# A change to a kernel

A Trainium2 kernel in Tile for eight cores. Each change is traced through the code before it is run; then its result is given, and at the end why.

## The inputs

From the reference program:

~~~python
D_MODEL = 1024
BATCH = 1
SEQ = 256
DEPTH = 2
MLSTM_HEADS = 4
MLSTM_QK_DIM = 128
MLSTM_V_DIM = 256
MLSTM_CHUNK = 64
CONV_K = 4
SB_HEADS = 16
SB_HEAD_DIM = D_MODEL // SB_HEADS
Q_BLOCK = 128
N_EXPERTS = 64
TOP_K = 8
N_GROUPS = 8
TOPK_GROUPS = 4
EXPERT_FF = 128
SHARED_FF = 256
ROUTED_SCALE = 2.5
EPS = 1e-6
MLSTM_QK = MLSTM_HEADS * MLSTM_QK_DIM
MLSTM_V = MLSTM_HEADS * MLSTM_V_DIM
SB_WIDTH = SB_HEADS * SB_HEAD_DIM
IN_WIDTH = 2 * MLSTM_QK + 2 * MLSTM_V + 2 * MLSTM_HEADS + 3 * SB_WIDTH + 2 * D_MODEL
kernel_name = 'hybrid_mlstm_stickbreak_moe'
_drawn_inputs = setup_float32
def setup_float32(seed: int = 0) -> dict:
    key = jax.random.key(0)
    ks = jax.random.split(key, 24)
    nrm = lambda k, shape, sc: jax.random.normal(k, shape, jnp.float32) * sc
    E, F, FS = N_EXPERTS, EXPERT_FF, SHARED_FF
    return {
        'x': nrm(ks[0], (BATCH, SEQ, D_MODEL), 1.0),
        'c': nrm(ks[1], (BATCH, D_MODEL), 1.0),
        'ada_w': nrm(ks[2], (DEPTH, D_MODEL, 6 * D_MODEL), 0.5 * D_MODEL ** -0.5),
        'ada_b': nrm(ks[3], (DEPTH, 6 * D_MODEL), 0.02),
        'norm1_w': 1.0 + nrm(ks[4], (DEPTH, D_MODEL), 0.05),
        'w_in': nrm(ks[5], (DEPTH, D_MODEL, IN_WIDTH), D_MODEL ** -0.5),
        'conv_w': nrm(ks[6], (DEPTH, CONV_K, 2 * MLSTM_QK), CONV_K ** -0.5),
        'conv_b': nrm(ks[7], (DEPTH, 2 * MLSTM_QK), 0.02),
        'm_igate_b': nrm(ks[8], (DEPTH, MLSTM_HEADS), 0.1),
        'm_fgate_b': 3.0 + nrm(ks[9], (DEPTH, MLSTM_HEADS), 0.5),
        'm_norm_w': 1.0 + nrm(ks[10], (DEPTH, MLSTM_V), 0.05),
        'w_proj_a': nrm(ks[11], (DEPTH, MLSTM_V, D_MODEL), MLSTM_V ** -0.5),
        'w_proj_b': nrm(ks[12], (DEPTH, SB_WIDTH, D_MODEL), SB_WIDTH ** -0.5),
        'w_out': nrm(ks[13], (DEPTH, D_MODEL, D_MODEL), D_MODEL ** -0.5),
        'norm2_w': 1.0 + nrm(ks[14], (DEPTH, D_MODEL), 0.05),
        'router_w': nrm(ks[15], (DEPTH, D_MODEL, E), D_MODEL ** -0.5),
        'router_b': nrm(ks[16], (DEPTH, E), 0.01),
        'w_gate': nrm(ks[17], (DEPTH, E, D_MODEL, F), D_MODEL ** -0.5),
        'w_up': nrm(ks[18], (DEPTH, E, D_MODEL, F), D_MODEL ** -0.5),
        'w_down': nrm(ks[19], (DEPTH, E, F, D_MODEL), F ** -0.5),
        'sh_gate': nrm(ks[20], (DEPTH, D_MODEL, FS), D_MODEL ** -0.5),
        'sh_up': nrm(ks[21], (DEPTH, D_MODEL, FS), D_MODEL ** -0.5),
        'sh_down': nrm(ks[22], (DEPTH, FS, D_MODEL), FS ** -0.5),
        'final_norm_w': 1.0 + nrm(ks[23], (D_MODEL,), 0.05),
    }
def setup_float32(seed=0):
    import zlib
    import numpy as np
    out = dict(_drawn_inputs(seed))
    spreads = {}
    factors = {'conv_b': 4.56, 'm_igate_b': 64.0}
    for name, (base, spread) in spreads.items():
        noise = np.random.default_rng([zlib.crc32(name.encode()), seed]).standard_normal(out[name].shape)
        drawn = base * np.exp(spread * noise) if base else spread * noise
        out[name] = __import__('jax').numpy.asarray(drawn.astype(out[name].dtype))
    for name, factor in factors.items():
        out[name] = (out[name] * factor).astype(out[name].dtype)
    return out
def setup_inputs():
    return {k: jnp.asarray(v).astype(jnp.bfloat16) for k, v in setup_float32(0).items()}
~~~

## The kernel

This version passes the check below. Parts that the changes do not touch are left out, as marked.

~~~python
from concourse import mybir
import concourse.bass as bass
F32 = mybir.dt.float32
BF = mybir.dt.bfloat16
AF = mybir.ActivationFunctionType
ALU = mybir.AluOpType
W8 = ("core_a", "core_b", "hbm")
G = [list(range(8))]
EPS = 1e-6
NEG = -1e30
def input_shard_spec():
    return {
        "c": (None, W8),
        "ada_w": (None, W8, None),
        "w_proj_a": (None, None, W8),
        "w_proj_b": (None, None, W8),
        "w_out": (None, W8, None),
        "m_norm_w": (None, W8),
        "w_gate": (None, W8, None, None),
        "w_up": (None, W8, None, None),
        "w_down": (None, W8, None, None),
        "sh_gate": (None, None, W8),
# ... lines 23 to 25 left out
def kernel(tc, ins, outs):
    nc = tc.nc
    V, A, T, P = nc.vector, nc.scalar, nc.tensor, nc.gpsimd
    out = outs[0].ap()
    E = mybir.EngineType
    LNEXP = "natural_log_exp_and_others"
    SILU = "silu_and_others"
    pid = nc.partition_id()
    hd = pid // 2
    half = pid % 2
    def gate(load, on):
        tc.add_manual_dep(
            load.ins, on.ins.name,
            mybir.DependencyInfo(mybir.DependencyClass.Sync, mybir.DependencyReason.DATA),
            reason="bulk load window",
        )
# ... lines 42 to 46 left out
    ):
        wpool = tc.sbuf_pool(name="wts", bufs=1)
        wp = wpool.__enter__()
        def ps(shape, dt=F32, tag="ps"):
            return pp.tile(shape, dt, name="ps", tag=tag)
        def wk(name, shape, dt=F32, bufs=1, tag=None):
            return sp.tile(shape, dt, name=name, tag=tag or name, bufs=bufs)
        ada = [{}, {}]
        def load_ada(l, h):
            ada[l][h] = wp.tile([128, 2048], BF, name=f"ada{l}_{h}", tag=f"ada_{l * h}_{h}")
            return nc.sync.dma_start(out=ada[l][h][:], in_=ins["ada_w"][l, :, h * 2048 : (h + 1) * 2048])
        BLK = dict(q=0, k=512, v=1024, o=2048, sq=3080, sk=4104, sv=5128, ga=6152, gb=7176)
        win = [{}, {}]
        def load_win(l, nm):
            w = ins["w_in"]
            if nm == "if":
                t = wp.tile([128, 8, 8], BF, name="w_if", tag="w_if")
                src = w[l, :, 3072:3080]
            elif nm == "v":
                t = wp.tile([128, 8, 256], BF, name="w_v", tag="w_v")
                src = w[l, :, bass.ds(hd * 256 + BLK[nm], 256)]
            else:
                t = wp.tile([128, 8, 128], BF, name=f"w_{nm}", tag=f"w_{nm}")
                base = hd if nm in ("q", "k") else pid
                src = w[l, :, bass.ds(base * 128 + BLK[nm], 128)]
            win[l][nm] = t
            return nc.sync.dma_start(out=t[:], in_=src.rearrange("(p k) c -> p k c", k=8))
        proj = [{}, {}]
        def load_proj(l, nm):
            if nm == "w_out":
                t = wp.tile([128, 1024], BF, name="w_out", tag=f"w_out{l}")
                r = nc.sync.dma_start(out=t[:], in_=ins["w_out"][l])
            else:
                t = wp.tile([128, 8, 128], BF, name=nm, tag=f"{nm}{l}")
                r = nc.sync.dma_start(out=t[:], in_=ins[nm][l].rearrange("(r p) c -> p r c", p=128))
            proj[l][nm] = t
            return r
        moe = [{}, {}]
        def load_exp(l, e):
            g = wp.tile([128, 8, 128], BF, name="wg", tag="wg", bufs=9)
            u = wp.tile([128, 8, 128], BF, name="wu", tag="wu", bufs=9)
            d = wp.tile([128, 1024], BF, name="wd", tag="wd", bufs=9)
            r = nc.sync.dma_start(out=g[:], in_=ins["w_gate"][l, e].rearrange("(p k) c -> p k c", k=8))
            nc.sync.dma_start(out=u[:], in_=ins["w_up"][l, e].rearrange("(p k) c -> p k c", k=8))
            nc.sync.dma_start(out=d[:], in_=ins["w_down"][l, e])
            moe[l][e] = (g, u, d)
            return r
        shd_t = cp.tile([128, 2, 1024], BF, name="shd_t")
        shw = [None, None]
        def load_shared(l):
            t = wp.tile([128, 8, 64], BF, name="shgu", tag=f"shgu{l}")
            r = nc.sync.dma_start(out=t[:, :, 0:32], in_=ins["sh_gate"][l].rearrange("(p k) c -> p k c", k=8))
            nc.sync.dma_start(out=t[:, :, 32:64], in_=ins["sh_up"][l].rearrange("(p k) c -> p k c", k=8))
            nc.sync.dma_start(out=shd_t[0:32, l, :], in_=ins["sh_down"][l])
            shw[l] = t
            return r
        A.preload_act_table_set(LNEXP)
        c_sb = cp.tile([128, 1], BF, name="c_sb")
        load_ada(0, 0)
        nc.scalar.dma_start(out=c_sb[:], in_=ins["c"][:, :].rearrange("o p -> p o"))
        x_nat = wp.tile([128, 2, 1024], BF, name="x_nat", tag="ada_1_1")
        nc.sync.dma_start(out=x_nat[:], in_=ins["x"][0].rearrange("(i t) d -> t i d", t=128))
        nw = cp.tile([128, 5, 8], BF, name="nw")
        nc.sync.dma_start(out=nw[:, 0:2, :], in_=ins["norm1_w"][:, :].rearrange("l (p r) -> p l r", r=8))
        adab = cp.tile([128, 12, 8], BF, name="adab")
# ... lines 112 to 115 left out
        x_own = cp.tile([32, 1024], BF, name="x_own")
        fz = cp.tile([128, 512], BF, name="fz")
        V.memset(fz[:], 0.5)
        def fill(n):
            if n:
                pf = ps([128, 512])
                for _ in range(n):
                    T.matmul(pf[:], lhsT=fz[:, 0:128], rhs=fz[:], start=True, stop=True)
        epst = cp.tile([128, 1], F32, name="epst")
        V.memset(epst[:], EPS)
        identf = cp.tile([128, 128], F32, name="identf")
# ... lines 127 to 131 left out
        ident = cp.tile([128, 128], BF, name="ident")
        V.tensor_copy(ident[:], identf[:])
        rows = cp.tile([32, 128], BF, name="rows")
        V.memset(rows[:], 0.0)
        mdiag = cp.tile([128, 256], F32, name="mdiag")
        V.memset(mdiag[:], 0.0)
        ntri = cp.tile([128, 128], F32, name="ntri")
        V.memset(ntri[:], -1.0)
        sel = cp.tile([8, 8, 128], BF, name="sel")
        V.memset(sel[:].rearrange("p a b -> p (a b)"), 1.0)
        triu = cp.tile([128, 128], F32, name="triu")
# ... lines 143 to 147 left out
        mneg = cp.tile([128, 128], BF, name="mneg")
# ... lines 149 to 165 left out
        skz = [cp.tile([128, 256], BF, name=f"skz{i}") for i in range(2)]
        svz = [cp.tile([128, 2, 128], BF, name=f"svz{i}") for i in range(2)]
# ... lines 168 to 170 left out
        shid = cp.tile([128, 256], BF, name="shid")
        P.memset(shid[:], 0.0)
        qk_pad = cp.tile([128, 2, 260], BF, name="qk_pad")
        P.memset(qk_pad[:].rearrange("p a b -> p (a b)"), 0.0)
        cf = cp.tile([128, 4], F32, name="cf")
# ... lines 176 to 179 left out
        chl = cp.tile([128, 2], BF, name="chl")
        V.tensor_copy(chl[:, 0:1], cf[:, 2:3])
        V.tensor_tensor(chl[:, 1:2], cf[:, 2:3], chl[:, 0:1], op=ALU.subtract)
        oinv = cp.tile([128, 128], BF, name="oinv")
        nones = cp.tile([128, 128], F32, name="nones")
        ones = cp.tile([128, 128], F32, name="ones")
        onesb = cp.tile([128, 1], BF, name="onesb")
        zrow = cp.tile([128, 256], F32, name="zrow")
        V.memset(oinv[:], 1.0 / 1024.0)
        V.memset(nones[:], -1.0)
        V.memset(ones[:], 1.0)
        V.memset(onesb[:], 1.0)
        V.memset(zrow[:], 0.0)
        V.memset(shd_t[:].rearrange("p a b -> p (a b)"), 0.0)
        def mod_mm(pst, idx, l, j, b):
            a = ada[l][j // 2]
            v = a[:, (j % 2) * 1024 : (j % 2) * 1024 + 1024].rearrange("k (p r) -> k r p", r=8)
            T.matmul(pst[:, idx, :], lhsT=v[:, b, :], rhs=chl[:], start=True, stop=True)
        fill(9)
        pm0 = ps([128, 16, 2])
        for j in (0, 1):
            for b in range(8):
                mod_mm(pm0, j * 8 + b, 0, j, b)
        m0 = cp.tile([128, 16], F32, name="m0")
        g_m0 = V.tensor_reduce(m0[:], pm0[:], axis=mybir.AxisListType.X, op=ALU.add)
        m0all = cp.tile([128, 8, 16], F32, name="m0all")
        with tc.collective(replica_groups=G, shared_outs=[m0all[:]], sems=1) as cc:
            (rs,) = cc.sems
            inc = cc.remote_dma_broadcast_einops(m0all[:], m0[:], remote_sem=rs, repeat="R p f -> S p R f")
            cc.wait_inc(rs, inc, acquire=[m0all[:]])
        gate(load_win(0, "sk"), g_m0)
        load_win(0, "if")
        cw, cb = ins["conv_w"], ins["conv_b"]
        for qk in range(2):
            off = qk * 512 + hd * 128
            nc.sync.dma_start(
                out=rows[qk * 10 : qk * 10 + 8, :],
                in_=cw[:, :, bass.ds(off, 128)].rearrange("l j c -> (l j) c"),
            )
            nc.sync.dma_start(out=rows[qk * 10 + 8 : qk * 10 + 10, :], in_=cb[:, bass.ds(off, 128)])
        nc.sync.dma_start(out=rows[20:22, :], in_=ins["m_norm_w"][:, :])
        ifb = cp.tile([128, 2, 8], BF, name="ifb")
        nc.sync.dma_start(
            out=ifb[:, 0, :], in_=ins["m_fgate_b"][:, :].rearrange("l h -> (l h)").partition_broadcast(128)
        )
        nc.sync.dma_start(
            out=ifb[:, 1, :], in_=ins["m_igate_b"][:, :].rearrange("l h -> (l h)").partition_broadcast(128)
        )
        for nm in ("q", "k", "v", "sv", "o", "ga", "gb"):
            load_win(0, nm)
        nc.sync.dma_start(out=x_own[:], in_=ins["x"][0, bass.ds(pid * 32, 32), :])
        load_ada(0, 1)
        load_ada(0, 2)
        nc.sync.dma_start(out=nw[:, 2:4, :], in_=ins["norm2_w"][:, :].rearrange("l (p r) -> p l r", r=8))
        nc.sync.dma_start(out=nw[:, 4, :], in_=ins["final_norm_w"].ap().rearrange("(p r) -> p r", r=8))
        rb = cp.tile([32, 2, 64], BF, name="rb")
        nc.sync.dma_start(
            out=rb[:].rearrange("p l e -> p (l e)"),
            in_=ins["router_b"][:, :].rearrange("l e -> (l e)").partition_broadcast(32),
        )
        rw = cp.tile([128, 2, 512], BF, name="rw")
        for l in range(2):
            nc.sync.dma_start(out=rw[:, l, :], in_=ins["router_w"][l].rearrange("(p s) e -> p (s e)", s=8))
        for nm in ("w_proj_b", "w_proj_a", "w_out"):
            load_proj(0, nm)
        load_shared(0)
        load_ada(1, 0)
        load_ada(1, 1)
        load_ada(1, 2)
        h1T = wk("h1T", [128, 256, 8], BF)
        ssq = cp.tile([128, 2], F32, name="ssq")
        rs0 = cp.tile([128, 2], F32, name="rs0")
        dg = cp.tile([128, 2, 2, 128], BF, name="dg")
        dgf = cp.tile([128, 2, 128], F32, name="dgf")
        for i in range(2):
            junk = wk("junk", [128, 1024], BF)
            A.activation(junk[:], x_nat[:, i, :], AF.Square, accum_out=ssq[:, i : i + 1])
        A.activation(rs0[:], ssq[:], AF.Ln, scale=1.0 / 1024, bias=epst[:])
        A.activation(rs0[:], rs0[:], AF.Exp, scale=-0.5)
        for i in range(2):
            V.tensor_scalar(dgf[:, i, :], identf[:], rs0[:, i : i + 1], None, op0=ALU.mult)
            V.tensor_copy(dg[:, i, 0, :], dgf[:, i, :])
            V.tensor_tensor(dg[:, i, 1, :], dgf[:, i, :], dg[:, i, 0, :], op=ALU.subtract)
        pxbs = []
        for bb in range(4):
            pxb = ps([128, 2, 256])
            for b2 in range(2):
                b = bb * 2 + b2
                for i in range(2):
                    xv = x_nat[:, i, :].rearrange("t (p r) -> t r p", r=8)[:, b, :]
                    o = pxb[:, b2, i * 128 : (i + 1) * 128]
                    T.matmul(o, lhsT=xv, rhs=dg[:, i, 0, :], start=True, stop=False)
                    T.matmul(o, lhsT=xv, rhs=dg[:, i, 1, :], start=False, stop=True)
            pxbs.append(pxb)
        nwf = cp.tile([128, 5, 8], F32, name="nwf")
        V.tensor_copy(nwf[:, 0:2], nw[:, 0:2])
        mod0 = cp.tile([128, 2, 8], F32, name="mod0")
# ... lines 277 to 281 left out
        ws0 = cp.tile([128, 8], F32, name="ws0")
# ... lines 283 to 293 left out
        cols = cp.tile([128, 32], F32, name="cols")
        ncb = cp.tile([128, 32], F32, name="ncb")
        cdiag = cp.tile([128, 2, 2, 4, 128], BF, name="cdiag")
        ifbo = cp.tile([128, 2, 2], F32, name="ifbo")
        rwf = cp.tile([128, 2, 8, 64], F32, name="rwf")
        rbf = cp.tile([32, 2, 64], F32, name="rbf")
        def build_cdiag(l):
            for qk in range(2):
                for j in range(4):
                    ci = qk * 10 + l * 4 + j
                    V.tensor_scalar(cdiag[:, l, qk, j, :], ident[:], cols[:, ci : ci + 1], None, op0=ALU.mult)
        def early_params():
            V.tensor_copy(
                ifbo[:],
                ifb[:].rearrange("p f (l h) -> p f l h", l=2)[:, :, :, bass.ds(hd, 1)].rearrange(
                    "p f l h -> p f (l h)"
                ),
            )
        def conv_params():
            pcol = ps([128, 32], BF)
            T.transpose(pcol[:], rows[:], ident[0:32, 0:32])
            V.tensor_copy(cols[:], pcol[:])
            V.tensor_scalar(ncb[:], cols[:], -1.0, None, op0=ALU.mult)
            build_cdiag(0)
        def late_params():
            V.tensor_copy(nwf[:, 2:5], nw[:, 2:5])
            V.tensor_copy(rwf[:].rearrange("p l s e -> p (l s e)"), rw[:].rearrange("p l f -> p (l f)"))
            V.tensor_copy(rbf[:], rb[:])
        early_params()
        conv_params()
        modo = cp.tile([128, 12, 8], F32, name="modo")
        def mods_mm(pm1, ljs, lo, hi):
            for i, (l, j) in enumerate(ljs):
                for b in range(8):
                    if lo <= i * 8 + b < hi:
                        mod_mm(pm1, i * 8 + b, l, j, b)
        def mods_send(pm1, n, tagn):
            m1 = cp.tile([128, 8 * n], F32, name="m1" + tagn)
            V.tensor_reduce(m1[:], pm1[:], axis=mybir.AxisListType.X, op=ALU.add)
            m1all = wk("m1all", [128, 8, 48])[:, :, 0 : 8 * n]
            allgather(m1[:], m1all)
            return m1all
        ljs_a = [(0, j) for j in range(2, 6)]
        ljs_b = [(1, j) for j in range(6)]
        def rest_mods_fin(ljs, m1all):
            n = len(ljs)
            o = ljs[0][0] * 6 + ljs[0][1]
            dst = modo[:, o : o + n, :]
            V.tensor_reduce(
                dst.rearrange("p j b -> p (j b)"), m1all.rearrange("p r f -> p f r"),
                axis=mybir.AxisListType.X, op=ALU.add,
            )
            V.tensor_tensor(dst, dst, adab[:, o : o + n, :], op=ALU.add)
        ws = cp.tile([128, 4, 8], F32, name="ws")
        def make_ws(i, lj, nwi):
            V.scalar_tensor_tensor(
                ws[:, i, :], modo[:, lj, :], 1.0, nwf[:, nwi, :], op0=ALU.add, op1=ALU.mult
            )
        def exchange(src, dst, **kw):
            with tc.collective(replica_groups=G, shared_outs=[dst], sems=1) as cc:
                (rs,) = cc.sems
                inc = cc.remote_dma_broadcast_einops(dst, src, remote_sem=rs, **kw)
                cc.wait_inc(rs, inc, acquire=[dst])
        def allgather(src, dst, pat="R p f -> S p R f"):
            exchange(src, dst, repeat=pat)
        def alltoall(src, dst, pat="R p (S c) -> S p R c"):
            exchange(src, dst, rearrange=pat)
        S3 = [128, 32, 8]
        def tb(v):
            return v.unsqueeze(1).to_broadcast(S3)
        def square(xt):
            sq = wk("sqx", S3, BF)
            A.activation(sq[:], xt[:], AF.Square)
            return sq
        def norm_mod(pr, wv, sh):
            sq = square(pr)
            xw = wk("xw", S3)
            V.tensor_tensor(xw[:], pr[:], tb(wv), op=ALU.mult)
            fill(4)
            p2 = ps([128, 32])
            for s in range(8):
                T.matmul(p2[:], lhsT=oinv[:], rhs=sq[:, :, s], start=s == 0, stop=s == 7)
            rstd = wk("rstd", [128, 32])
            A.activation(rstd[:], p2[:], AF.Ln, bias=epst[:])
            A.activation(rstd[:], rstd[:], AF.Exp, scale=-0.5)
            xn = wk("xT", S3, bufs=2)
            A.copy(xn[:], pr[:])
            V.tensor_tensor(xw[:], xw[:], rstd[:].unsqueeze(2).to_broadcast(S3), op=ALU.mult)
            ho = wk("ho", S3, BF)
            g = V.tensor_tensor(ho[:], xw[:], tb(sh), op=ALU.add)
            return xw, ho, g, xn
        def evac(part, acc, i, gv):
            if i % 2:
                return V.tensor_tensor(
                    part[:, :, 2 * i : 2 * i + 2].rearrange("p t s -> p s t"), acc[i][:],
                    gv[:, 2 * i : 2 * i + 2].unsqueeze(2).to_broadcast([128, 2, 256]), op=ALU.mult,
                )
            for s in (2 * i, 2 * i + 1):
                g = A.activation(part[:, :, s], acc[i][:, s % 2, :], AF.Copy, scale=gv[:, s : s + 1])
            return g
        def reduce_into_x(xt, part, wait_work):
            rcv = wk("rcv", [128, 8, 256], BF)
            alltoall(part[:].rearrange("p t s -> p (t s)"), rcv[:])
            pr = ps(S3)
            prf = pr[:].rearrange("p t s -> p (t s)")
            T.matmul(prf, lhsT=identf[:], rhs=xt[:].rearrange("p t s -> p (t s)"), start=True, stop=False)
            wait_work()
            for r in range(8):
                T.matmul(prf, lhsT=ident[:], rhs=rcv[:, r, :], start=False, stop=r == 7)
            return pr
        def sig_ln_exp(e):
            V.tensor_scalar(e, e, 1e18, None, op0=ALU.min)
            A.activation(e, e, AF.Ln, bias=1.0)
            A.activation(e, e, AF.Exp, scale=-1.0)
        for l in range(2):
            w = win[l]
            def projT(dst, wt):
                for k in range(8):
                    r = T.matmul(dst, lhsT=wt[:, k, :], rhs=h1T[:, :, k], start=k == 0, stop=k == 7)
                return r
            def projN(dst, wt, tt):
                for k in range(8):
                    r = T.matmul(
                        dst, lhsT=h1T[:, tt * 128 : (tt + 1) * 128, k], rhs=wt[:, k, :], start=k == 0, stop=k == 7
                    )
                return r
            psq = ps([128, 256])
            projT(psq[:], w["sq"])
            sqT = wk("sqT", [128, 256], BF)
            A.mul(sqT[:], psq[:], 0.125)
            psk = ps([128, 256])
            projT(psk[:], w["sk"])
            wif2 = wk("wif2", [128, 8, 2], BF)
            for f in range(2):
                V.tensor_copy(wif2[:, :, f : f + 1], w["if"][:, :, bass.ds(hd + (4 if f == 0 else 0), 1)])
            V.tensor_copy(skz[0][0:64, :], psk[0:64, :])
            V.tensor_copy(skz[1][64:128, :], psk[64:128, :])
            pq = ps([128, 256])
            projT(pq[:], w["q"])
            V.tensor_copy(qk_pad[:, 0, 4:260], pq[:])
            pk = ps([128, 256])
            projT(pk[:], w["k"])
            A.copy(qk_pad[:, 1, 4:260], pk[:])
            ptiny = ps([128, 16])
            pfi = ptiny[:, 0:4].rearrange("p (a b) -> p a b", a=2)
            for tt in range(2):
                projN(pfi[:, tt, :], wif2, tt)
            fb = ifbo[:, 0, l : l + 1]
            ib = ifbo[:, 1, l : l + 1]
            fa = wk("fa", [128, 2])
            fm = wk("fm", [128, 2])
            A.activation(fa[:], pfi[:, :, 0], AF.Abs, bias=fb)
            A.activation(fa[:], fa[:], AF.Exp, scale=-1.0)
            A.activation(fa[:], fa[:], AF.Ln, bias=1.0)
            V.tensor_scalar(fm[:], pfi[:, :, 0], fb, 0.0, op0=ALU.add, op1=ALU.min)
            V.tensor_tensor(fm[:], fm[:], fa[:], op=ALU.subtract)
            zs = []
            for h in range(2):
                z = ps([128, 384])
                T.matmul(z[:, 0:256], lhsT=skz[h][:, 0:128], rhs=sqT[:], start=True, stop=False, skip_group_check=True)
                T.matmul(
                    z[:, 256:384], lhsT=skz[h][:, 128:256], rhs=sqT[:, 128:256], start=False, stop=False,
                    skip_group_check=True,
                )
                T.matmul(z[:, 0:128], lhsT=ident[:], rhs=mneg[:], start=False, stop=False, skip_group_check=True)
                T.matmul(z[:, 256:384], lhsT=ident[:], rhs=mneg[:], start=False, stop=True, skip_group_check=True)
                zs.append(z)
            spxs = []
            def softplus(h):
                ab = wk("ab", [128, 384], bufs=2)
                A.activation(ab[:], zs[h][:], AF.Abs)
                A.activation(ab[:], ab[:], AF.Exp, scale=-1.0)
                A.activation(ab[:], ab[:], AF.Ln, bias=1.0)
                spx = wk("spx", [128, 384], bufs=2)
                V.scalar_tensor_tensor(spx[:], zs[h][:], 0.0, ab[:], op0=ALU.max, op1=ALU.add)
                spxs.append(spx)
# ... lines 470 to 509 left out
            for qk in range(2):
                bi = qk * 10 + 8 + l
                A.activation(sg[:, qk, :], sg[:, qk, :], AF.Ln, bias=1.0)
                A.activation(sg[:, qk, :], sg[:, qk, :], AF.Exp, scale=-1.0)
                V.scalar_tensor_tensor(
                    qkT[:, qk, :], pcv[:, qk, :], cols[:, bi : bi + 1], sg[:, qk, :], op0=ALU.add, op1=ALU.mult
                )
            Dm = wk("Dm", [128, 384])
            A.activation(Dm[:, 0:256], nR[:, 0:256], AF.Exp, bias=ucl[:, 0:1])
            A.activation(Dm[:, 256:384], nR[:, 256:384], AF.Exp, bias=ucl[:, 1:2])
            psv = ps([128, 2, 128])
            for tt in range(2):
                projN(psv[:, tt, :], w["sv"], tt)
            V.tensor_copy(svz[0][:, :, 0:64], psv[:, :, 0:64])
            V.tensor_copy(svz[1][:, :, 64:128], psv[:, :, 64:128])
            atts = []
            for h in range(2):
                z, spx = zs[h], spxs[h]
                T.matmul(z[:, 0:256], lhsT=ntri[:], rhs=spx[:, 0:256], start=False, stop=False, skip_group_check=True)
                T.matmul(
                    z[:, 128:256], lhsT=nones[:], rhs=spx[:, 256:384], start=False, stop=False, skip_group_check=True
                )
                T.matmul(z[:, 256:384], lhsT=ntri[:], rhs=spx[:, 256:384], start=False, stop=True, skip_group_check=True)
                at = wk("at", [128, 384], BF, bufs=2)
                A.activation(at[:], z[:], AF.Exp)
                atts.append(at)
            psc = ps([128, 384])
            T.matmul(psc[:, 0:256], lhsT=qkT[:, 1, 0:128], rhs=qkT[:, 0, :], start=True, stop=True)
            T.matmul(psc[:, 256:384], lhsT=qkT[:, 1, 128:256], rhs=qkT[:, 0, 128:256], start=True, stop=True)
            Wm = wk("Wm", [128, 384], BF)
            V.scalar_tensor_tensor(Wm[:], psc[:], 128.0**-0.5, Dm[:], op0=ALU.mult, op1=ALU.mult)
            pR = ptiny[:, 6:8]
            for i in range(2):
                T.matmul(
                    pR[:, i : i + 1], lhsT=Rt[0:1, i * 128 : (i + 1) * 128], rhs=ones[0:1, 0:1], start=True, stop=True
                )
            eM = wk("eM", [128, 2])
            V.tensor_tensor(eM[:], pR, Bs[:], op=ALU.add)
            pso = ps([128, 2, 128])
            for tt in range(2):
                projN(pso[:, tt, :], w["o"], tt)
            sgo = wk("sgo", [128, 2, 128])
            A.activation(eM[:], eM[:], AF.Exp, scale=-1.0)
            A.activation(sgo[:], pso[:], AF.Exp, scale=-1.0)
            phs = ps([128, 256])
            for h in range(2):
                T.matmul(
                    phs[:], lhsT=svz[h][:, 0, :], rhs=atts[h][:, 0:256], start=h == 0, stop=False, skip_group_check=True
                )
                T.matmul(
                    phs[:, 128:256], lhsT=svz[h][:, 1, :], rhs=atts[h][:, 256:384], start=False, stop=h == 1,
                    skip_group_check=True,
                )
            hsT = wk("hsT", [128, 256], BF)
            A.copy(hsT[:], phs[:])
            hsA = wk("hsA", [128, 8, 256], BF)
            allgather(hsT[:], hsA[:])
            sig_ln_exp(sgo[:])
            pn = [ps([128, 256]) for _ in range(2)]
            pden = ptiny[:, 8:10]
            T.matmul(pden[:, 0:1], lhsT=Wm[:, 0:128], rhs=onesb[:], start=True, stop=True)
            T.matmul(pden[:, 1:2], lhsT=Wm[:, 128:256], rhs=onesb[:], start=True, stop=False)
            T.matmul(pden[:, 1:2], lhsT=Wm[:, 256:384], rhs=onesb[:], start=False, stop=True)
            T.matmul(pn[0][:], lhsT=Wm[:, 0:128], rhs=vt[:, 0, :], start=True, stop=True)
            T.matmul(pn[1][:], lhsT=Wm[:, 128:256], rhs=vt[:, 0, :], start=True, stop=False)
            T.matmul(pn[1][:], lhsT=Wm[:, 256:384], rhs=vt[:, 1, :], start=False, stop=True)
            ad = wk("ad", [128, 4])
            ss = wk("ss", [128, 2])
            A.activation(ad[:, 0:2], pden, AF.Abs)
            for tt in range(2):
                jk = wk("jk", [128, 256], BF, bufs=2)
                A.activation(jk[:], pn[tt][:], AF.Square, accum_out=ss[:, tt : tt + 1])
            V.tensor_tensor(ad[:, 0:2], ad[:, 0:2], eM[:], op=ALU.max)
            V.reciprocal(ad[:, 0:2], ad[:, 0:2])
            V.tensor_tensor(ad[:, 2:4], ad[:, 0:2], ad[:, 0:2], op=ALU.mult)
            V.tensor_tensor(ss[:], ss[:], ad[:, 2:4], op=ALU.mult)
            A.activation(ss[:], ss[:], AF.Ln, scale=1.0 / 256, bias=epst[:])
            A.activation(ss[:], ss[:], AF.Exp, scale=-0.5)
            hmw = wk("hmw", [128, 2, 128])
            for tt in range(2):
                V.tensor_tensor(hmw[:, tt, :], pn[tt][:, 0:128], sgo[:, tt, :], op=ALU.mult)
            V.tensor_tensor(ss[:], ss[:], ad[:, 0:2], op=ALU.mult)
            hmN = [wk(f"hmN{tt}", [128, 128], BF) for tt in range(2)]
            A.activation(hmN[0][:], hmw[:, 0, :], AF.Copy, scale=ss[:, 0:1])
            V.tensor_scalar(hmN[1][:], hmw[:, 1, :], ss[:, 1:2], None, op0=ALU.mult)
            pg = ps([128, 2, 256])
            projT(pg[:, 0, :], w["ga"])
            projT(pg[:, 1, :], w["gb"])
            phT = ps([128, 256], BF)
            for tt in (1, 0):
                T.transpose(phT[:, tt * 128 : (tt + 1) * 128], hmN[tt][:], ident[:])
            hmT = wk("hmT", [128, 256], BF)
            g_hm = V.tensor_scalar(hmT[:], phT[:], cols[:, 20 + l : 21 + l], None, op0=ALU.mult)
            hmA = wk("hmA", [128, 8, 256], BF)
            allgather(hmT[:], hmA[:])
            sgab = wk("sgab", [128, 2, 256])
            A.activation(sgab[:], pg[:], AF.Exp, scale=-1.0)
            sig_ln_exp(sgab[:])
            if l == 0:
                gate(load_exp(0, 0), g_hm)
                load_exp(0, 1)
                late_params()
                pm_a = ps([128, 32, 2])
                mods_mm(pm_a, ljs_a, 0, 32)
                m_a = mods_send(pm_a, 4, "a")
                xT = wk("xT", S3, bufs=2)
                px = ps(S3)
                for s in range(8):
# ... lines 618 to 627 left out
            for r in range(8):
                T.matmul(pa[:], lhsT=proj[l]["w_proj_a"][:, r, :], rhs=hmA[:, r, :], start=r == 0, stop=r == 7)
            ya = wk("ya", [128, 256])
            V.tensor_tensor(ya[:], pa[:], sgab[:, 0, :], op=ALU.mult)
            yT = wk("yT", [128, 256], BF)
            V.tensor_tensor(yT[:], ya[:], yb[:], op=ALU.add)
            acc = [ps([128, 2, 256]) for _ in range(4)]
            wo = proj[l]["w_out"][:].rearrange("k (p r) -> k r p", r=8)
            part = wk("part", [128, 256, 8], BF, tag="hsA")
            if l == 0:
                rest_mods_fin(ljs_a, m_a)
                make_ws(0, 4, 2)
            for s in range(8):
                T.matmul(acc[s // 2][:, s % 2, :], lhsT=wo[:, s, :], rhs=yT[:], start=True, stop=True)
                if s % 2:
                    g_ev = evac(part, acc, s // 2, modo[:, l * 6 + 2, :])
            gate(load_exp(l, 2 + l), g_ev)
            if l == 0:
                build_cdiag(1)
                A.copy(xT[:], px[:])
                pm_b = ps([128, 48, 2])
                def wait_work():
                    mods_mm(pm_b, ljs_b, 0, 24)
                    fill(5)
            else:
                def wait_work():
                    fill(9)
            pr = reduce_into_x(xT, part, wait_work)
            hf, ho, g_ho, xT = norm_mod(pr, ws[:, 2 * l, :], modo[:, l * 6 + 3, :])
            A.preload_act_table_set(SILU)
            h2T = wk("h2T", [128, 256, 8], BF)
            allgather(ho[:].rearrange("p t s -> p (t s)"), h2T[:].rearrange("p (r t) s -> p r (t s)", r=8))
            V.tensor_tensor(hf[:], hf[:], tb(modo[:, l * 6 + 3, :]), op=ALU.add)
            gate(load_exp(l, 3 + l), g_ho)
            if l == 0:
                mods_mm(pm_b, ljs_b, 24, 48)
            else:
                fill(6)
            plt = ps([32, 64])
            for s in range(8):
                T.matmul(plt[:], lhsT=hf[:, :, s], rhs=rwf[:, l, s, :], start=s == 0, stop=s == 7)
            hus = {}
            def gu(e):
                g_w, u_w, _ = moe[l][e]
                pgu = ps([128, 2, 256])
                for i, ww in enumerate((g_w, u_w)):
                    for k in range(8):
                        T.matmul(pgu[:, i, :], lhsT=ww[:, k, :], rhs=h2T[:, :, k], start=k == 0, stop=k == 7)
                sl_ = wk("silu", [128, 256], BF, bufs=3)
                A.activation(sl_[:], pgu[:, 0, :], AF.Silu)
                hu = wk("hu", [128, 256], BF, bufs=8)
                V.tensor_tensor(hu[:], sl_[:], pgu[:, 1, :], op=ALU.mult)
                hus[e] = hu
            def gush():
                psh = ps([64, 256])
                for k in range(8):
                    T.matmul(psh[:], lhsT=shw[l][:, k, :], rhs=h2T[:, :, k], start=k == 0, stop=k == 7)
                ssg = wk("ssg", [32, 256], BF)
                A.activation(ssg[:], psh[0:32, :], AF.Silu)
                V.tensor_tensor(shid[0:32, :], ssg[:], psh[32:64, :], op=ALU.mult)
# ... lines 688 to 736 left out
            gtT = wk("gtT", [64, 32], BF)
            g_gt = V.tensor_copy(gtT[:], pgt[:])
            gown = wk("gown", [8, 8, 32], BF)
            alltoall(gtT[:], gown[:], "R (S e) t -> S e R t")
            if l == 0:
                m_b = mods_send(pm_b, 6, "b")
            if l == 0:
                gate(load_exp(0, 4), g_gt)
                for e in (5, 6, 7):
                    load_exp(0, e)
                for nm in ("sq", "sk", "if", "q", "k", "v"):
                    load_win(1, nm)
            else:
                gate(load_exp(1, 5), g_gt)
                load_exp(1, 6)
                load_exp(1, 7)
            gush()
            gu(2)
            def down(hid, dview, acc, first):
                for s in range(8):
                    r = T.matmul(
                        acc[s // 2][:, s % 2, :], lhsT=dview[:, s, :], rhs=hid[:],
                        start=first and s % 2 == 0, stop=False, skip_group_check=True,
                    )
                return r
            def dexp(e):
                return down(hids[e], moe[l][e][2][:].rearrange("k (p r) -> k r p", r=8), acc, False)
# ... lines 764 to 781 left out
            if l == 0:
                rest_mods_fin(ljs_b, m_b)
                make_ws(1, 7, 1)
                make_ws(2, 10, 3)
            part = wk("part", [128, 256, 8], BF, tag="hsA")
            d7 = moe[l][7][2][:].rearrange("k (p r) -> k r p", r=8)
            dexp(6)
            for s in range(8):
                T.matmul(
                    acc[s // 2][:, s % 2, :], lhsT=d7[:, s, :], rhs=hids[7][:],
                    start=False, stop=s % 2 == 1, skip_group_check=True,
                )
                if s % 2:
                    g_ev = evac(part, acc, s // 2, modo[:, l * 6 + 5, :])
            if l == 0:
                gate(load_win(1, "sv"), g_ev)
            pr = reduce_into_x(xT, part, lambda: fill(9))
            if l == 0:
                _, ho, g_ho, xT = norm_mod(pr, ws[:, 1, :], modo[:, 6, :])
                h1T = wk("h1T", [128, 256, 8], BF)
                allgather(ho[:].rearrange("p t s -> p (t s)"), h1T[:].rearrange("p (r t) s -> p r (t s)", r=8))
                fill(14)
                gate(load_win(1, "o"), g_ho)
                for nm in ("ga", "gb"):
                    load_win(1, nm)
                for nm in ("w_proj_a", "w_proj_b", "w_out"):
                    load_proj(1, nm)
                load_shared(1)
                for e in range(3):
                    load_exp(1, e)
        wpool.__exit__(None, None, None)
        with tc.sbuf_pool(name="fin", bufs=1) as fp:
# ... lines 814 to 822 left out
            y32 = fp.tile([32, 128, 8], BF, name="y32")
# ... lines 824 to 828 left out
            yA = fp.tile([32, 8, 1024], BF, name="yA")
# ... lines 830 to 836 left out
~~~

## The check

Each version is built for the chip and then run in the instruction-level simulator with its race detector on. The run must end, and the outputs must be finite and agree with the reference within bounds. A version can fail by a data race, a semaphore race, a deadlock, NaN or inf, wrong values, a read of memory that it has not written, or a refusal by the build. The simulator fills memory that was never written with NaN and refuses most reads of bytes that still belong to an earlier tile. Tile gives a tile its slot at its first write; tiles of one tag take their slots in the order in which the code first writes them, while other ready work may be reordered; a deadlock over slots is found when the kernel is built.

## Change 1, to the kernel above

~~~diff
--- before.py
+++ after.py
@@ -59,6 +59,11 @@
         win = [{}, {}]
         def load_win(l, nm):
             w = ins["w_in"]
+            if nm == "sv":
+                t = wp.tile([128, 8, 130], BF, name="w_sv", tag="w_sv")
+                win[l][nm] = t
+                src = w[l, :, bass.ds(pid * 128 + BLK[nm], 128)]
+                return nc.sync.dma_start(out=t[:, :, 0:128], in_=src.rearrange("(p k) c -> p k c", k=8))
             if nm == "if":
                 t = wp.tile([128, 8, 8], BF, name="w_if", tag="w_if")
                 src = w[l, :, 3072:3080]
@@ -190,7 +195,6 @@
         V.memset(ones[:], 1.0)
         V.memset(onesb[:], 1.0)
         V.memset(zrow[:], 0.0)
-        V.memset(shd_t[:].rearrange("p a b -> p (a b)"), 0.0)
         def mod_mm(pst, idx, l, j, b):
             a = ada[l][j // 2]
             v = a[:, (j % 2) * 1024 : (j % 2) * 1024 + 1024].rearrange("k (p r) -> k r p", r=8)
@@ -202,6 +206,7 @@
                 mod_mm(pm0, j * 8 + b, 0, j, b)
         m0 = cp.tile([128, 16], F32, name="m0")
         g_m0 = V.tensor_reduce(m0[:], pm0[:], axis=mybir.AxisListType.X, op=ALU.add)
+        fill(6)
         m0all = cp.tile([128, 8, 16], F32, name="m0all")
         with tc.collective(replica_groups=G, shared_outs=[m0all[:]], sems=1) as cc:
             (rs,) = cc.sems
@@ -225,7 +230,7 @@
         nc.sync.dma_start(
             out=ifb[:, 1, :], in_=ins["m_igate_b"][:, :].rearrange("l h -> (l h)").partition_broadcast(128)
         )
-        for nm in ("q", "k", "v", "sv", "o", "ga", "gb"):
+        for nm in ("sv", "q", "k", "v", "o", "ga", "gb"):
             load_win(0, nm)
         nc.sync.dma_start(out=x_own[:], in_=ins["x"][0, bass.ds(pid * 32, 32), :])
         load_ada(0, 1)
@@ -240,25 +245,25 @@
         rw = cp.tile([128, 2, 512], BF, name="rw")
         for l in range(2):
             nc.sync.dma_start(out=rw[:, l, :], in_=ins["router_w"][l].rearrange("(p s) e -> p (s e)", s=8))
-        for nm in ("w_proj_b", "w_proj_a", "w_out"):
-            load_proj(0, nm)
-        load_shared(0)
-        load_ada(1, 0)
-        load_ada(1, 1)
-        load_ada(1, 2)
+        load_proj(0, "w_proj_b")
         h1T = wk("h1T", [128, 256, 8], BF)
         ssq = cp.tile([128, 2], F32, name="ssq")
         rs0 = cp.tile([128, 2], F32, name="rs0")
         dg = cp.tile([128, 2, 2, 128], BF, name="dg")
         dgf = cp.tile([128, 2, 128], F32, name="dgf")
-        for i in range(2):
-            junk = wk("junk", [128, 1024], BF)
-            A.activation(junk[:], x_nat[:, i, :], AF.Square, accum_out=ssq[:, i : i + 1])
+        junk = wk("junk", [128, 1024], BF)
+        junkf = wk("junkf", [128, 1024], tag="rcv")
+        A.activation(junk[:], x_nat[:, 0, :], AF.Square, accum_out=ssq[:, 0:1])
+        V.scalar_tensor_tensor(
+            junkf[:], x_nat[:, 1, :], 1.0, x_nat[:, 1, :], op0=ALU.mult, op1=ALU.mult, accum_out=ssq[:, 1:2]
+        )
         A.activation(rs0[:], ssq[:], AF.Ln, scale=1.0 / 1024, bias=epst[:])
         A.activation(rs0[:], rs0[:], AF.Exp, scale=-0.5)
         for i in range(2):
             V.tensor_scalar(dgf[:, i, :], identf[:], rs0[:, i : i + 1], None, op0=ALU.mult)
+        for i in range(2):
             V.tensor_copy(dg[:, i, 0, :], dgf[:, i, :])
+        for i in range(2):
             V.tensor_tensor(dg[:, i, 1, :], dgf[:, i, :], dg[:, i, 0, :], op=ALU.subtract)
         pxbs = []
         for bb in range(4):
@@ -334,7 +339,8 @@
             allgather(m1[:], m1all)
             return m1all
         ljs_a = [(0, j) for j in range(2, 6)]
-        ljs_b = [(1, j) for j in range(6)]
+        ljs_b = [(1, j) for j in range(4)]
+        ljs_c = [(1, j) for j in range(4, 6)]
         def rest_mods_fin(ljs, m1all):
             n = len(ljs)
             o = ljs[0][0] * 6 + ljs[0][1]
@@ -369,7 +375,7 @@
             sq = square(pr)
             xw = wk("xw", S3)
             V.tensor_tensor(xw[:], pr[:], tb(wv), op=ALU.mult)
-            fill(4)
+            fill(2)
             p2 = ps([128, 32])
             for s in range(8):
                 T.matmul(p2[:], lhsT=oinv[:], rhs=sq[:, :, s], start=s == 0, stop=s == 7)
@@ -417,27 +423,21 @@
                         dst, lhsT=h1T[:, tt * 128 : (tt + 1) * 128, k], rhs=wt[:, k, :], start=k == 0, stop=k == 7
                     )
                 return r
+            for f in range(2):
+                V.tensor_copy(w["sv"][:, :, 128 + f : 129 + f], w["if"][:, :, bass.ds(hd + (4 if f == 0 else 0), 1)])
             psq = ps([128, 256])
             projT(psq[:], w["sq"])
             sqT = wk("sqT", [128, 256], BF)
             A.mul(sqT[:], psq[:], 0.125)
             psk = ps([128, 256])
             projT(psk[:], w["sk"])
-            wif2 = wk("wif2", [128, 8, 2], BF)
-            for f in range(2):
-                V.tensor_copy(wif2[:, :, f : f + 1], w["if"][:, :, bass.ds(hd + (4 if f == 0 else 0), 1)])
             V.tensor_copy(skz[0][0:64, :], psk[0:64, :])
             V.tensor_copy(skz[1][64:128, :], psk[64:128, :])
-            pq = ps([128, 256])
-            projT(pq[:], w["q"])
-            V.tensor_copy(qk_pad[:, 0, 4:260], pq[:])
-            pk = ps([128, 256])
-            projT(pk[:], w["k"])
-            A.copy(qk_pad[:, 1, 4:260], pk[:])
             ptiny = ps([128, 16])
-            pfi = ptiny[:, 0:4].rearrange("p (a b) -> p a b", a=2)
+            psv = ps([128, 2, 130])
             for tt in range(2):
-                projN(pfi[:, tt, :], wif2, tt)
+                projN(psv[:, tt, :], w["sv"], tt)
+            pfi = psv[:, :, 128:130]
             fb = ifbo[:, 0, l : l + 1]
             ib = ifbo[:, 1, l : l + 1]
             fa = wk("fa", [128, 2])
@@ -447,6 +447,14 @@
             A.activation(fa[:], fa[:], AF.Ln, bias=1.0)
             V.tensor_scalar(fm[:], pfi[:, :, 0], fb, 0.0, op0=ALU.add, op1=ALU.min)
             V.tensor_tensor(fm[:], fm[:], fa[:], op=ALU.subtract)
+            V.tensor_copy(svz[0][:, :, 0:64], psv[:, :, 0:64])
+            V.tensor_copy(svz[1][:, :, 64:128], psv[:, :, 64:128])
+            pq = ps([128, 256])
+            projT(pq[:], w["q"])
+            V.tensor_copy(qk_pad[:, 0, 4:260], pq[:])
+            pk = ps([128, 256])
+            projT(pk[:], w["k"])
+            A.copy(qk_pad[:, 1, 4:260], pk[:])
             zs = []
             for h in range(2):
                 z = ps([128, 384])
@@ -517,11 +525,6 @@
             Dm = wk("Dm", [128, 384])
             A.activation(Dm[:, 0:256], nR[:, 0:256], AF.Exp, bias=ucl[:, 0:1])
             A.activation(Dm[:, 256:384], nR[:, 256:384], AF.Exp, bias=ucl[:, 1:2])
-            psv = ps([128, 2, 128])
-            for tt in range(2):
-                projN(psv[:, tt, :], w["sv"], tt)
-            V.tensor_copy(svz[0][:, :, 0:64], psv[:, :, 0:64])
-            V.tensor_copy(svz[1][:, :, 64:128], psv[:, :, 64:128])
             atts = []
             for h in range(2):
                 z, spx = zs[h], spxs[h]
@@ -533,6 +536,13 @@
                 at = wk("at", [128, 384], BF, bufs=2)
                 A.activation(at[:], z[:], AF.Exp)
                 atts.append(at)
+                if h == 0:
+                    pso = ps([128, 2, 128])
+                    for tt in range(2):
+                        projN(pso[:, tt, :], w["o"], tt)
+                    sgo = wk("sgo", [128, 2, 128])
+                    A.activation(sgo[:], pso[:], AF.Exp, scale=-1.0)
+                    sig_ln_exp(sgo[:])
             psc = ps([128, 384])
             T.matmul(psc[:, 0:256], lhsT=qkT[:, 1, 0:128], rhs=qkT[:, 0, :], start=True, stop=True)
             T.matmul(psc[:, 256:384], lhsT=qkT[:, 1, 128:256], rhs=qkT[:, 0, 128:256], start=True, stop=True)
@@ -545,26 +555,9 @@
                 )
             eM = wk("eM", [128, 2])
             V.tensor_tensor(eM[:], pR, Bs[:], op=ALU.add)
-            pso = ps([128, 2, 128])
-            for tt in range(2):
-                projN(pso[:, tt, :], w["o"], tt)
-            sgo = wk("sgo", [128, 2, 128])
             A.activation(eM[:], eM[:], AF.Exp, scale=-1.0)
-            A.activation(sgo[:], pso[:], AF.Exp, scale=-1.0)
-            phs = ps([128, 256])
-            for h in range(2):
-                T.matmul(
-                    phs[:], lhsT=svz[h][:, 0, :], rhs=atts[h][:, 0:256], start=h == 0, stop=False, skip_group_check=True
-                )
-                T.matmul(
-                    phs[:, 128:256], lhsT=svz[h][:, 1, :], rhs=atts[h][:, 256:384], start=False, stop=h == 1,
-                    skip_group_check=True,
-                )
-            hsT = wk("hsT", [128, 256], BF)
-            A.copy(hsT[:], phs[:])
-            hsA = wk("hsA", [128, 8, 256], BF)
-            allgather(hsT[:], hsA[:])
-            sig_ln_exp(sgo[:])
+            pg = ps([128, 2, 256])
+            projT(pg[:, 0, :], w["ga"])
             pn = [ps([128, 256]) for _ in range(2)]
             pden = ptiny[:, 8:10]
             T.matmul(pden[:, 0:1], lhsT=Wm[:, 0:128], rhs=onesb[:], start=True, stop=True)
@@ -573,12 +566,28 @@
             T.matmul(pn[0][:], lhsT=Wm[:, 0:128], rhs=vt[:, 0, :], start=True, stop=True)
             T.matmul(pn[1][:], lhsT=Wm[:, 128:256], rhs=vt[:, 0, :], start=True, stop=False)
             T.matmul(pn[1][:], lhsT=Wm[:, 256:384], rhs=vt[:, 1, :], start=False, stop=True)
+            phs = ps([128, 256])
+            for h in range(2):
+                T.matmul(
+                    phs[:], lhsT=svz[h][:, 0, :], rhs=atts[h][:, 0:256], start=h == 0, stop=False, skip_group_check=True
+                )
+                T.matmul(
+                    phs[:, 128:256], lhsT=svz[h][:, 1, :], rhs=atts[h][:, 256:384], start=False, stop=h == 1,
+                    skip_group_check=True,
+                )
             ad = wk("ad", [128, 4])
             ss = wk("ss", [128, 2])
             A.activation(ad[:, 0:2], pden, AF.Abs)
             for tt in range(2):
                 jk = wk("jk", [128, 256], BF, bufs=2)
                 A.activation(jk[:], pn[tt][:], AF.Square, accum_out=ss[:, tt : tt + 1])
+            hsT = wk("hsT", [128, 256], BF)
+            g_hs = A.copy(hsT[:], phs[:])
+            hsA = wk("hsA", [128, 8, 256], BF)
+            allgather(hsT[:], hsA[:])
+            if l == 0:
+                gate(load_proj(0, "w_proj_a"), g_hs)
+                load_proj(0, "w_out")
             V.tensor_tensor(ad[:, 0:2], ad[:, 0:2], eM[:], op=ALU.max)
             V.reciprocal(ad[:, 0:2], ad[:, 0:2])
             V.tensor_tensor(ad[:, 2:4], ad[:, 0:2], ad[:, 0:2], op=ALU.mult)
@@ -592,8 +601,6 @@
             hmN = [wk(f"hmN{tt}", [128, 128], BF) for tt in range(2)]
             A.activation(hmN[0][:], hmw[:, 0, :], AF.Copy, scale=ss[:, 0:1])
             V.tensor_scalar(hmN[1][:], hmw[:, 1, :], ss[:, 1:2], None, op0=ALU.mult)
-            pg = ps([128, 2, 256])
-            projT(pg[:, 0, :], w["ga"])
             projT(pg[:, 1, :], w["gb"])
             phT = ps([128, 256], BF)
             for tt in (1, 0):
@@ -606,8 +613,9 @@
             A.activation(sgab[:], pg[:], AF.Exp, scale=-1.0)
             sig_ln_exp(sgab[:])
             if l == 0:
-                gate(load_exp(0, 0), g_hm)
-                load_exp(0, 1)
+                gate(load_ada(1, 0), g_hm)
+                load_ada(1, 1)
+                load_shared(0)
                 late_params()
                 pm_a = ps([128, 32, 2])
                 mods_mm(pm_a, ljs_a, 0, 32)
@@ -637,18 +645,25 @@
             if l == 0:
                 rest_mods_fin(ljs_a, m_a)
                 make_ws(0, 4, 2)
+            else:
+                rest_mods_fin(ljs_c, m_c)
+                make_ws(2, 10, 3)
             for s in range(8):
                 T.matmul(acc[s // 2][:, s % 2, :], lhsT=wo[:, s, :], rhs=yT[:], start=True, stop=True)
                 if s % 2:
                     g_ev = evac(part, acc, s // 2, modo[:, l * 6 + 2, :])
-            gate(load_exp(l, 2 + l), g_ev)
+            if l == 0:
+                gate(load_exp(0, 0), g_ev)
+                load_exp(0, 1)
+            else:
+                gate(load_exp(1, 3), g_ev)
             if l == 0:
                 build_cdiag(1)
                 A.copy(xT[:], px[:])
-                pm_b = ps([128, 48, 2])
+                pm_b = ps([128, 32, 2])
                 def wait_work():
-                    mods_mm(pm_b, ljs_b, 0, 24)
-                    fill(5)
+                    mods_mm(pm_b, ljs_b, 0, 32)
+                    fill(4)
             else:
                 def wait_work():
                     fill(9)
@@ -658,11 +673,11 @@
             h2T = wk("h2T", [128, 256, 8], BF)
             allgather(ho[:].rearrange("p t s -> p (t s)"), h2T[:].rearrange("p (r t) s -> p r (t s)", r=8))
             V.tensor_tensor(hf[:], hf[:], tb(modo[:, l * 6 + 3, :]), op=ALU.add)
-            gate(load_exp(l, 3 + l), g_ho)
-            if l == 0:
-                mods_mm(pm_b, ljs_b, 24, 48)
+            if l == 0:
+                gate(load_exp(0, 2), g_ho)
             else:
-                fill(6)
+                gate(load_exp(1, 4), g_ho)
+            fill(6)
             plt = ps([32, 64])
             for s in range(8):
                 T.matmul(plt[:], lhsT=hf[:, :, s], rhs=rwf[:, l, s, :], start=s == 0, stop=s == 7)
@@ -739,12 +754,13 @@
             gown = wk("gown", [8, 8, 32], BF)
             alltoall(gtT[:], gown[:], "R (S e) t -> S e R t")
             if l == 0:
-                m_b = mods_send(pm_b, 6, "b")
-            if l == 0:
-                gate(load_exp(0, 4), g_gt)
-                for e in (5, 6, 7):
+                m_b = mods_send(pm_b, 4, "b")
+            if l == 0:
+                gate(load_exp(0, 3), g_gt)
+                for e in (4, 5, 6, 7):
                     load_exp(0, e)
-                for nm in ("sq", "sk", "if", "q", "k", "v"):
+                load_ada(1, 2)
+                for nm in ("sq", "sk", "if", "sv", "q", "k"):
                     load_win(1, nm)
             else:
                 gate(load_exp(1, 5), g_gt)
@@ -782,7 +798,7 @@
             if l == 0:
                 rest_mods_fin(ljs_b, m_b)
                 make_ws(1, 7, 1)
-                make_ws(2, 10, 3)
+                pm_c = ps([128, 16, 2])
             part = wk("part", [128, 256, 8], BF, tag="hsA")
             d7 = moe[l][7][2][:].rearrange("k (p r) -> k r p", r=8)
             dexp(6)
@@ -794,13 +810,18 @@
                 if s % 2:
                     g_ev = evac(part, acc, s // 2, modo[:, l * 6 + 5, :])
             if l == 0:
-                gate(load_win(1, "sv"), g_ev)
-            pr = reduce_into_x(xT, part, lambda: fill(9))
+                gate(load_win(1, "v"), g_ev)
+            def wait_work():
+                if l == 0:
+                    mods_mm(pm_c, ljs_c, 0, 16)
+                fill(5 if l == 0 else 9)
+            pr = reduce_into_x(xT, part, wait_work)
             if l == 0:
                 _, ho, g_ho, xT = norm_mod(pr, ws[:, 1, :], modo[:, 6, :])
                 h1T = wk("h1T", [128, 256, 8], BF)
                 allgather(ho[:].rearrange("p t s -> p (t s)"), h1T[:].rearrange("p (r t) s -> p r (t s)", r=8))
-                fill(14)
+                m_c = mods_send(pm_c, 2, "c")
+                fill(13)
                 gate(load_win(1, "o"), g_ho)
                 for nm in ("ga", "gb"):
                     load_win(1, nm)
~~~

### Trace

1. The diff, hunk by hunk.
- `load_win` "sv": tile `[128, 8, 130]`, tag `w_sv`; the DMA fills columns 0:128.
- `V.memset(shd_t...)` is deleted (pool `cp`).
- `fill(6)` is added after `g_m0`: one PSUM tile.
- Startup loads are reordered; several go to later, gated points. `ada[1][*]`, `w_proj_a`, `w_out` and `load_shared(0)` move.
- Squares: half 0 on ScalarE, half 1 on VectorE through `junkf`, tag `rcv`. The `dg` loops are split.
- `ljs_b` shrinks to j = 0..3; `ljs_c` holds j = 4, 5. `norm_mod` fills 2 instead of 4.
- Layer top: gate columns are copied into `w["sv"]`; `psv` is `[128, 2, 130]` and yields `pfi`; `wif2` goes; the q and k projections come later.
- `pso`/`sgo`, `pg[:, 0, :]`, `phs`, `hsT` and its allgather move.
- Expert loads shift: 0, 1 at `g_ev`, 2 at `g_ho`, 3..7 at `g_gt`, then `load_ada(1, 2)`.
- `pm_b` is 32 pairs, `pm_c` 16; `m_c` is sent at the end of layer 0 and finished in layer 1.

2. `w_sv`. Do all 130 columns have a writer before the projection? The DMA writes `t[:, :, 0:128]`. At layer top, f = 0 writes column 128 from `w["if"]` index hd + 4, and f = 1 writes column 129 from index hd. `projN(psv[:, tt, :], w["sv"], tt)` follows both. In layer 0 "if" is loaded before the list beginning with "sv"; in layer 1 the list has "sq", "sk", "if", "sv". Column order matches the old `wif2`, so `pfi[:, :, 0]` is still the forget gate. Every column has a named writer.

3. `psv` in PSUM. It takes 2 × 130 × 4 = 1040 bytes, inside one 2048-byte bank. For tt = 0 the eight matmuls over k = 0..7 finish before tt = 1 starts with `start=True`. That start clears the bank's written-bits but not its data, as the Trainium skill's PSUM page states, and nothing accumulates into the tt = 0 half again. The same holds for `pg`: the ga half is complete when gb starts. Both groups survive.

4. `junkf`. It is `[128, 1024]` fp32 = 4096 bytes; `rcv` is 8 × 256 × 2 = 4096 bytes, so the slot does not grow. The VectorE operation reads `x_nat[:, 1, :]` twice, from the same partitions in SBUF, writes fp32, and accumulates to `ssq[:, 1:2]`. ScalarE writes `ssq[:, 0:1]`; the `AF.Ln` reads both columns. The operands are legal and both columns are written. The first `rcv` is written much later, behind the whole first half of layer 0; the slot dependency covers the local side.

5. Ada tiles. Tags are `ada_{l * h}_{h}`: (1,0) gives `ada_0_0`, (1,1) gives `ada_1_1` shared with `x_nat`, and (1,2) gives `ada_2_2`. The (1,0) load follows readers of `ada[0][0]` in `pm0`. The (1,1) load follows the `x_nat` squares and the `pxb` matmuls. `ljs_b` with 4 j values needs halves 0 and 1; its first index is 0 and last is 31, fitting `pm_b` of 32. `ljs_c` needs `ada[1][2]`, loaded after expert 7 in layer 0, before `mods_mm(pm_c, ljs_c, 0, 16)`, indices 0..15. The indices close.

6. Does layer 1 read `modo` or `ws` too early? `rest_mods_fin(ljs_b, m_b)` writes modo 6:10; `make_ws(1, 7, 1)` needs 7. Layer 1 then runs `rest_mods_fin(ljs_c, m_c)` into 10:12 before `make_ws(2, 10, 3)`, which precedes `norm_mod` with `ws[:, 2, :]`. `modo` 8 and 9 come from b, 11 from c. `m1all` holds 48 columns, and n = 4, 4, 2 uses 32, 32, 16. All reads follow their writers.

7. Could the moved PSUM tiles or SP loads cycle? Around `phs`, the printed code can hold `ptiny`, `psc`, `pg`, two `pn` and `phs`: six, under eight banks, and each earlier reader precedes in code. The left-out lines 470 to 509 hide the other tiles, so the total cannot be completed. On SP, `w_proj_a` waits for `g_hs`, then `ada(1,0)` for `g_hm`, then experts for `g_ev`; each gate's producers need only loads issued before it. `w_proj_a` itself precedes its consumer, which needs `hmA` as well. `wg` has nine slots: layer 0 takes eight, (1,0) the ninth, and later ones wait on finished layer 0 experts. No cycle appears.

8. `svz`, `sgo` and `pso`. `svz` keeps two halves; the layer 1 copy comes after layer 0's `phs` matmuls. `sgo` is written by the Exp, then by `sig_ln_exp`, and read in `hmw`. The order is kept in code.

9. The deleted memset. Who now writes `shd_t` partitions 32 to 127? The only printed writer is `nc.sync.dma_start(out=shd_t[0:32, l, :], in_=ins["sh_down"][l])`, 32 partitions per layer. With the memset gone, partitions 32..127 have no printed writer: 96 partitions × 2048 elements.

10. Are these partitions read? The consumer is in left-out lines 764 to 781, so the exact call is not printed. What is printed: `shid` is `[128, 256]`, zeroed over all 128 partitions, while `gush` writes only `shid[0:32, :]`. `down(hid, dview, ...)` uses `rhs=hid[:]` and `lhsT=dview[:, s, :]`. Zeroing 128 partitions of `shid` serves a contraction over all 128, and then `lhsT` must span 128 partitions of `shd_t` as well. A 32-row call would need neither zeroing.

11. Would the zeros in `shid` mask this? For partitions 32..127 the product is NaN × 0, which is NaN, not 0. `shd_t` belongs to the constant pool `cp` and no shown tile precedes it in those bytes, so they are never written. The matmul over s = 0..7 reads them at its first instruction in layer 0; the result would otherwise poison all of `acc`, `part` and the residual. It does not depend on the schedule.

12. Weighing. The other moves close on the printed lines; PSUM pressure in the hidden middle is the remaining doubt. The deleted memset is the certain fault if the shared-expert down projection contracts over 128 partitions, which the zeroed `shid` strongly indicates. It is met first at that matmul, as a read of never-written SBUF. The forecast is a failure by an unwritten read, with a small chance that a hidden line slices to 32 rows or zeroes the tile elsewhere.

Verdict before the run: it reads memory that it has not written, or goes out of bounds (chance of passing: 10 in 100).

### Result

The version read memory that it had not written, or went out of bounds.

~~~text
concourse.bass_interp.WorkerFailure: Worker process crashed during simulation: 1 (exit code 1), 2 (exit code 1), 3 (exit code 1), 4 (exit code 1), 5 (exit code 1), 6 (exit code 1), 7 (exit code 1), 8 (exit code 1)
Worker 1 raised RuntimeError: Attempt to read data for sbuf tensor shd_t_115 (id: 6) accessed memory that's partially uninitialized
(The other workers' errors are in this exception's `raised`, and on stderr.)
~~~

## Trying a fix

Steps 9 to 11 found this fault: the tensor called partially uninitialized, `shd_t_115`, is `shd_t`, whose partitions 32 to 127 lost their only writer with the deleted memset. The repair here is to write them before the first down projection; the original early place does so, ahead of both `sh_down` loads.

~~~diff
--- before.py
+++ after.py
@@ -196,4 +196,5 @@
         V.memset(onesb[:], 1.0)
         V.memset(zrow[:], 0.0)
+        V.memset(shd_t[:].rearrange("p a b -> p (a b)"), 0.0)
         def mod_mm(pst, idx, l, j, b):
             a = ada[l][j // 2]
~~~

The memset writes all 128 partitions and both layers once, and each `load_shared` then overwrites only its 32 rows, ordered after the memset. No tile or slot is added. What remains is a fault that the crash hid in layer 1: `w_sv` rewritten, `m_c` finished late, or a race on a reused slot. On the printed lines `modo` 10:12 and `ws[:, 2, :]` are written before use, so a pass is likely. Chance of passing: 88 in 100.

The patched version passed the check.

The run confirms that the restored line cures the fault and that the check finds no second fault behind it; the patched version was not run on a chip. It gives up one part of the change, the removed memset, and keeps the rest. That the reader is a down projection rests on left-out lines. Another place to mend is a memset after `g_m0`, still ahead of both `load_shared` calls.

## Why change 1 failed

The rule comes from the check: here, a matmul that reads never-written memory fails. Zeros in `shid` do not excuse it, because the operand is read whatever it is multiplied by. In the kernel before the change the memset in setup protected this read.

On a chip (not run) leftover finite bytes times zero add nothing, while a leftover NaN or infinity would poison the sum.

The trace in hindsight. The forecast was right. Step 9 decided it, and the recount of 96 partitions by 2048 elements agrees. Steps 10 and 11 inferred the reader from the zeroed `shid`, since the call stands in left-out lines; the message confirms the tile, though not the instruction. Step 7 could not total the PSUM tiles for the same reason; a deadlock over slots is found when the kernel is built, and the patched version was built and passed with that order unchanged, which settles that doubt.

To carry over. When a change deletes a memset, set the rows the remaining writers cover against the rows each reader spans; here a zeroed partner operand does not make the unwritten rows of a matmul operand readable in the check.
